# A change to a kernel

A Trainium2 kernel in Tile. Each change is traced through the code before it is run; then its result is given, and at the end why.

## The reference

~~~python
import jax, jax.numpy as jnp
from jax import lax
import numpy as np
D_MODEL = 1024
BATCH = 1
SEQ = 2048
DEPTH = 1
LRU_HEADS = 16
LRU_HEAD_DIM = 64
D_LRU = LRU_HEADS * LRU_HEAD_DIM
SC_GROUPS = 8
SC_GROUP_DIM = 64
D_SC = SC_GROUPS * SC_GROUP_DIM
D_MIX = D_LRU + D_SC
D_IN = 2 * D_LRU + 3 * D_SC
LRU_CONV_WIDTH = 4
SC_CONV_WIDTH = 3
RG_C = 8.0
D_FF = 3 * D_MODEL
FFN_CONV_WIDTH = 3
EPS = 1e-6
kernel_name = "hymba_style_rglru_shortconv_convffn"
def rms_norm(x, g):
    xf = x.astype(jnp.float32)
    y = xf * lax.rsqrt(jnp.mean(xf * xf, axis=-1, keepdims=True) + EPS)
    return (y * g.astype(jnp.float32)).astype(x.dtype)
def causal_dwconv(x, w):
    k_width = w.shape[0]
    s = x.shape[1]
    xp = jnp.pad(x, ((0, 0), (k_width - 1, 0), (0, 0)))
    y = xp[:, 0:s] * w[0]
    for k in range(1, k_width):
        y = y + xp[:, k:k + s] * w[k]
    return y
def rg_lru(x, wa, ba, wx, bx, lam):
    bsz, s, c = x.shape
    xh = x.reshape(bsz, s, LRU_HEADS, LRU_HEAD_DIM)
    r = jax.nn.sigmoid(jnp.einsum('bshi,hij->bshj', xh, wa).reshape(bsz, s, c) + ba)
    i = jax.nn.sigmoid(jnp.einsum('bshi,hij->bshj', xh, wx).reshape(bsz, s, c) + bx)
    log_a = -RG_C * r.astype(jnp.float32) * jax.nn.softplus(-lam.astype(jnp.float32))
    a = jnp.exp(log_a)
    mult = jnp.sqrt(-jnp.expm1(2.0 * log_a))
    b = mult * (i * x).astype(jnp.float32)
    def combine(left, right):
        a1, b1 = left
        a2, b2 = right
        return a1 * a2, a2 * b1 + b2
    _, h = lax.associative_scan(combine, (a, b), axis=1)
    return h.astype(x.dtype)
def setup_inputs(seed: int = 0) -> dict:
    key = jax.random.key(seed)
    ks = jax.random.split(key, 20)
    f32 = jnp.float32
    res_scale = (2.0 * DEPTH) ** -0.5
    x = jax.random.normal(ks[0], (BATCH, SEQ, D_MODEL), f32)
    norm1_g = 1.0 + 0.02 * jax.random.normal(ks[1], (DEPTH, D_MODEL), f32)
    w_in = jax.random.normal(ks[2], (DEPTH, D_MODEL, D_IN), f32) * D_MODEL ** -0.5
    lru_conv_w = jax.random.normal(ks[3], (DEPTH, LRU_CONV_WIDTH, D_LRU), f32) * LRU_CONV_WIDTH ** -0.5
    lru_conv_b = 0.02 * jax.random.normal(ks[4], (DEPTH, D_LRU), f32)
    lru_wa = jax.random.normal(ks[5], (DEPTH, LRU_HEADS, LRU_HEAD_DIM, LRU_HEAD_DIM), f32) * LRU_HEAD_DIM ** -0.5
    lru_ba = 0.02 * jax.random.normal(ks[6], (DEPTH, D_LRU), f32)
    lru_wx = jax.random.normal(ks[7], (DEPTH, LRU_HEADS, LRU_HEAD_DIM, LRU_HEAD_DIM), f32) * LRU_HEAD_DIM ** -0.5
    lru_bx = 0.02 * jax.random.normal(ks[8], (DEPTH, D_LRU), f32)
    u = jax.random.uniform(ks[9], (DEPTH, D_LRU), f32, minval=0.9, maxval=0.999)
    a0 = u ** (1.0 / RG_C)
    lru_lambda = jnp.log(a0) - jnp.log1p(-a0)
    sc_conv_w = jax.random.normal(ks[10], (DEPTH, SC_CONV_WIDTH, D_SC), f32) * SC_CONV_WIDTH ** -0.5
    w_out = jax.random.normal(ks[11], (DEPTH, D_MIX, D_MODEL), f32) * D_MIX ** -0.5 * res_scale
    norm2_g = 1.0 + 0.02 * jax.random.normal(ks[12], (DEPTH, D_MODEL), f32)
    w_up = jax.random.normal(ks[13], (DEPTH, D_MODEL, 2 * D_FF), f32) * D_MODEL ** -0.5
    ffn_conv_w = jax.random.normal(ks[14], (DEPTH, FFN_CONV_WIDTH, 2 * D_FF), f32) * FFN_CONV_WIDTH ** -0.5
    w_down = jax.random.normal(ks[15], (DEPTH, D_FF, D_MODEL), f32) * D_FF ** -0.5 * res_scale
    final_g = 1.0 + 0.02 * jax.random.normal(ks[16], (D_MODEL,), f32)
    return {"x": x, "norm1_g": norm1_g, "w_in": w_in, "lru_conv_w": lru_conv_w,
            "lru_conv_b": lru_conv_b, "lru_wa": lru_wa, "lru_ba": lru_ba, "lru_wx": lru_wx,
            "lru_bx": lru_bx, "lru_lambda": lru_lambda, "sc_conv_w": sc_conv_w, "w_out": w_out,
            "norm2_g": norm2_g, "w_up": w_up, "ffn_conv_w": ffn_conv_w, "w_down": w_down,
            "final_g": final_g}
def reference(x, norm1_g, w_in, lru_conv_w, lru_conv_b, lru_wa, lru_ba, lru_wx, lru_bx,
              lru_lambda, sc_conv_w, w_out, norm2_g, w_up, ffn_conv_w, w_down, final_g):
    splits = [D_LRU, 2 * D_LRU, 2 * D_LRU + D_SC, 2 * D_LRU + 2 * D_SC]
    for l in range(DEPTH):
        h = rms_norm(x, norm1_g[l])
        z = jnp.einsum('bsd,de->bse', h, w_in[l])
        lru_x, lru_gate, sc_b, sc_c, sc_x = jnp.split(z, splits, axis=-1)
        lru_x = causal_dwconv(lru_x, lru_conv_w[l]) + lru_conv_b[l]
        y_lru = rg_lru(lru_x, lru_wa[l], lru_ba[l], lru_wx[l], lru_bx[l], lru_lambda[l]) \
            * jax.nn.gelu(lru_gate)
        y_sc = sc_b * causal_dwconv(sc_c * sc_x, sc_conv_w[l])
        y_mix = jnp.concatenate([y_lru, y_sc], axis=-1)
        x = x + jnp.einsum('bse,ed->bsd', y_mix, w_out[l])
        h = rms_norm(x, norm2_g[l])
        u = causal_dwconv(jnp.einsum('bsd,df->bsf', h, w_up[l]), ffn_conv_w[l])
        gate, up = jnp.split(u, 2, axis=-1)
        x = x + jnp.einsum('bsf,fd->bsd', jax.nn.gelu(gate) * up, w_down[l])
    return rms_norm(x, final_g)
_drawn_inputs = setup_inputs
def setup_inputs(seed=0):
    import zlib
    import numpy as np
    out = dict(_drawn_inputs(seed))
    spreads = {}
    factors = {'norm1_g': 3.493,
     'lru_ba': 55.859,
     'lru_bx': 57.883,
     'norm2_g': 17.363,
     'final_g': 8.176,
     'lru_conv_b': 5.713}
    for name, (base, spread) in spreads.items():
        noise = np.random.default_rng([zlib.crc32(name.encode()), seed]).standard_normal(out[name].shape)
        drawn = base * np.exp(spread * noise) if base else spread * noise
        out[name] = __import__('jax').numpy.asarray(drawn.astype(out[name].dtype))
    for name, factor in factors.items():
        out[name] = (out[name] * factor).astype(out[name].dtype)
    return out
~~~

## The kernel

This version passes the check below.

~~~python
from contextlib import ExitStack
import concourse.bass as bass
import concourse.tile as tile
from concourse import mybir
from concourse._compat import with_exitstack
F32 = mybir.dt.float32
F32R = mybir.dt.float32r
AF = mybir.ActivationFunctionType
ALU = mybir.AluOpType
P = 128
D = 1024
S = 2048
KC = D // P
T = 1024
NB = 512
NH = S // T
NLRU = 8
NSC = 4
NFF = 24
UNITS = [(u[0], int(u[1])) for u in "L0 L1 S0 L2 L3 S1 L4 L5 S2 L6 L7 S3".split()]
EPS = 1e-6
HP = 120
HW = 90
WARM = 11
NOUT = NLRU + NSC
NI = NFF // 2
W_OPS = ["W21", "W11", "W22", "W12"]
S_OPS = ["S1", "S2", "S3", "S4"]
F_OPS = ["B11", "B21", "B22", "T1", "T2", "T3", "T4"]
SWEEPS = [
    ("W11", "B11", True),
    ("S1", "T1", False),
    ("S2", "T2", True),
    ("W12", "B21", False),
    ("S3", "T3", True),
    ("S4", "B22", False),
    ("W22", "T4", True),
]
TAKEN = [
    [("11", 1, False)],
    [("12", 1, False), ("22", -1, False)],
    [("12", 1, False)],
    [("11", 1, True)],
    [("22", -1, True)],
    [("12", 1, True)],
    [("21", -1, True)],
]
PLACE = {"11": (0, 0), "12": (0, 1), "21": (1, 0), "22": (1, 1)}
O_G1, O_G2, O_GF = 0, 8, 16
O_LCW = 24
O_LCB = O_LCW + 32
O_BA = O_LCB + 8
O_BX = O_BA + 8
O_LAM = O_BX + 8
O_SCW = O_LAM + 8
O_FCW = O_SCW + 12
NPAR = O_FCW + 144
@with_exitstack
def block_kernel(
    ctx: ExitStack,
    tc: tile.TileContext,
    xT: bass.AP,
    w_in: bass.AP,
    w_gate: bass.AP,
    w_out: bass.AP,
    w_up: bass.AP,
    w_down: bass.AP,
    par: bass.AP,
    yT: bass.AP,
):
    nc = tc.nc
    ctx.enter_context(tc.manual_schedule(engines={mybir.EngineType.PE, mybir.EngineType.SP}))
    cp = ctx.enter_context(tc.tile_pool(name="cp", bufs=1))
    sb = ctx.enter_context(tc.tile_pool(name="sb", bufs=1))
    ub = ctx.enter_context(tc.tile_pool(name="ub", bufs=1))
    dr = ctx.enter_context(tc.tile_pool(name="dr", bufs=1, space=bass.MemoryType.DRAM))
    pp = ctx.enter_context(tc.tile_pool(name="pp", bufs=8, space=bass.MemoryType.PSUM))
    prm = cp.tile([P, NPAR], F32, name="prm")
    nc.sync.dma_start(prm, par)
    ones = cp.tile([P, P], F32, name="ones")
    nc.gpsimd.memset(ones, 1.0 / D)
    ones_r = cp.tile([P, P], F32R, name="ones_r")
    nc.scalar.activation(ones_r, ones, AF.Copy)
    eps = cp.tile([P, 1], F32, name="eps")
    nc.gpsimd.memset(eps, EPS)
    c8 = cp.tile([P, NLRU], F32, name="c8")
    nc8 = cp.tile([P, NLRU], F32, name="nc8")
    xl_halo = cp.tile([P, NLRU, 3], F32, name="xl_halo")
    h_last = cp.tile([P, NLRU], F32, name="h_last")
    p_halo = cp.tile([P, NSC, 2], F32, name="p_halo")
    u_halo = cp.tile([P, 2 * NFF, 2], F32, name="u_halo")
    y_d = [[dr.tile([P, T], F32, name=f"y_d{h}_{k}") for k in range(NOUT)] for h in range(NH)]
    f_d = [{o: [dr.tile([P, 2, NB], F32, name=f"f_d{h}_{o}_{k}") for k in range(NI // 2)] for o in F_OPS} for h in range(NH)]
    s_d = {o: [dr.tile([P, 2, NB], F32, name=f"s_d{o}_{k}") for k in range(NI // 2)] for o in S_OPS}
    x2_d = [[dr.tile([2, P, T], F32, name=f"x2_d{h}_{m}") for m in range(KC // 2)] for h in range(NH)]
    x3_d = [dr.tile([2, P, T], F32, name=f"x3_d{m}") for m in range(KC // 2)]
    def col(o):
        return prm[:, o : o + 1]
    def page(name, tag, bufs):
        return sb.tile([P, 2, NB], F32, name=name, tag=tag, bufs=bufs)
    def act(name):
        return page(name, "act", 28)
    def wpage(name):
        return page(name, "w", 10)
    def tmp(name):
        return page(name, "tmp", 7)
    def big(name):
        return ub.tile([P, T + 3], F32, name=name, tag="u", bufs=4)
    def raw_tile(name):
        return sb.tile([P, 6, NB], F32, name=name, tag="wr", bufs=2)
    def pst(name):
        return pp.tile([P, NB], F32, name=name, tag="ps")
    def pst2(name):
        return [pst(f"{name}_b{b}") for b in range(T // NB)]
    def flat(t):
        return t.rearrange("p a b -> p (a b)")
    def r32(ap):
        return ap.bitcast(F32R)
    def blk(b):
        return slice(b * NB, (b + 1) * NB)
    def decay_rates():
        z = cp.tile([P, NLRU], F32, name="dz")
        t = cp.tile([P, NLRU], F32, name="dt")
        e = cp.tile([P, NLRU], F32, name="de")
        s2 = cp.tile([P, NLRU], F32, name="ds2")
        lam = prm[:, O_LAM : O_LAM + NLRU]
        nc.vector.tensor_scalar(z, lam, -1.0, None, ALU.mult)
        nc.vector.tensor_tensor(z, z, lam, ALU.max)
        nc.scalar.activation(t, z, AF.Tanh, scale=1.0 / 16.0)
        nc.vector.tensor_scalar(e, t, 1.0, None, ALU.add)
        nc.vector.reciprocal(e, e)
        nc.vector.tensor_scalar(t, t, -1.0, 1.0, ALU.mult, ALU.add)
        nc.vector.tensor_tensor(e, e, t, ALU.mult)
        for _ in range(3):
            nc.vector.tensor_tensor(e, e, e, ALU.mult)
        nc.vector.tensor_scalar(t, e, 2.0, None, ALU.add)
        nc.vector.reciprocal(t, t)
        nc.vector.tensor_tensor(t, t, e, ALU.mult)
        nc.vector.tensor_tensor(s2, t, t, ALU.mult)
        nc.vector.tensor_scalar(e, s2, 1.0 / 21.0, None, ALU.mult)
        for k in range(9, 0, -1):
            nc.vector.scalar_tensor_tensor(e, e, 1.0 / (2 * k + 1), s2, ALU.add, ALU.mult)
        nc.vector.scalar_tensor_tensor(e, e, 1.0, t, ALU.add, ALU.mult)
        nc.vector.tensor_scalar(t, lam, -1.0, 0.0, ALU.mult, ALU.max)
        nc.vector.scalar_tensor_tensor(t, e, 2.0, t, ALU.mult, ALU.add)
        nc.vector.tensor_scalar(c8, t, 8.0, None, ALU.mult)
        nc.vector.tensor_scalar(nc8, t, -8.0, None, ALU.mult)
    waiting = []
    def defer(n, dst, src):
        waiting.append([n, dst, src])
    def tick():
        for w in waiting:
            w[0] -= 1
        while waiting and waiting[0][0] <= 0:
            _, dst, src = waiting.pop(0)
            nc.sync.dma_start(dst, src)
    def split(hi, lo, src):
        nc.scalar.activation(r32(hi), src, AF.Copy)
        nc.vector.tensor_tensor(r32(lo), src, hi, ALU.subtract)
    def mm3(ps, w, x, first, last):
        (whi, wlo), (xhi, xlo) = w, x
        for i, (a, b) in enumerate(((whi, xhi), (whi, xlo), (wlo, xhi))):
            nc.tensor.matmul(ps, r32(a), r32(b), start=(first and i == 0), stop=(last and i == 2))
    gate_raw = {}
    def load_parts(src, name, parts, gate=None):
        tile_ = raw_tile(f"wr_{name}")
        raw = flat(tile_)
        hi = flat(wpage(f"wh_{name}"))
        lo = flat(wpage(f"wl_{name}"))
        n = T // parts
        for i in range(parts):
            ks = slice(i * n, (i + 1) * n)
            nc.sync.dma_start(raw[:, ks], src[:, ks])
            with tc.high_priority(offset=HW):
                split(hi[:, ks], lo[:, ks], raw[:, ks])
            if gate is not None and i == 0:
                gate_raw[gate] = tile_[:, 4, : 2 * P]
                nc.sync.dma_start(gate_raw[gate], w_gate[gate])
            yield hi, lo
    def load_weights(src, name, gate=None):
        out = next(load_parts(src, name, 1, gate))
        tick()
        return out
    def wcol(hl, k):
        s = slice(k * P, (k + 1) * P)
        return hl[0][:, s], hl[1][:, s]
    def product_step(ps, w, x, first, last):
        (whi, wlo), (xhi, xlo) = w, x
        for i, (a, b) in enumerate(((whi, xhi), (whi, xlo), (wlo, xhi))):
            for t in range(T // NB):
                nc.tensor.matmul(
                    ps[t], r32(a), r32(b[:, blk(t)]), start=(first and i == 0), stop=(last and i == 2)
                )
    def product(ps, wts, acts):
        n = len(acts)
        for k in range(n):
            product_step(ps, wcol(wts, k), acts[k], k == 0, k == n - 1)
    def add_square(acc, src, first, name, eng):
        if first:
            nc.scalar.activation(acc, src, AF.Square)
        else:
            sq = flat(tmp(f"sq_{name}"))[:, : src.shape[-1]]
            nc.scalar.activation(sq, src, AF.Square)
            eng.tensor_tensor(acc, acc, sq, ALU.add)
    def mean_split(acc, name):
        n = acc.shape[-1]
        hi = flat(tmp(f"rh_{name}"))[:, :n]
        lo = flat(tmp(f"rl_{name}"))[:, :n]
        with tc.high_priority(offset=HP):
            split(hi, lo, acc)
        return hi, lo
    def inv_rms(acc, name, parts=None):
        n = acc.shape[-1]
        terms = parts or mean_split(acc, name)
        pss = [pst(f"ms_{name}_{t}") for t in range(0, n, NB)]
        for i, x in enumerate(terms):
            for b, p in enumerate(pss):
                nc.tensor.matmul(p, ones_r, r32(x[:, blk(b)]), start=i == 0, stop=i == len(terms) - 1)
        with tc.high_priority(offset=HP):
            y = flat(tmp(f"ry_{name}"))[:, :n]
            for b, p in enumerate(pss):
                nc.scalar.activation(y[:, blk(b)], p, AF.Abs_reciprocal_sqrt, bias=eps)
                nc.vector.scalar_tensor_tensor(acc[:, blk(b)], p, EPS, y[:, blk(b)], ALU.add, ALU.mult)
            nc.vector.scalar_tensor_tensor(acc, acc, -0.5, y, ALU.mult, ALU.mult)
            nc.vector.scalar_tensor_tensor(acc, acc, 1.5, y, ALU.add, ALU.mult)
        return acc
    def with_halo(name, n, half, store):
        t = big(name)
        if half == 0:
            nc.gpsimd.memset(t[:, 0:n], 0.0)
        else:
            nc.gpsimd.tensor_copy(t[:, 0:n], store)
        return t
    def keep_halo(t, n, half, store):
        if half < NH - 1:
            nc.gpsimd.tensor_copy(store, t[:, T : T + n])
    def conv(dst, src, taps, o_w, bias=None):
        last = taps - 1
        if bias is None:
            nc.scalar.activation(dst, src[:, last : last + T], AF.Copy, scale=col(o_w + last))
        else:
            nc.scalar.activation(dst, src[:, last : last + T], AF.Identity, scale=col(o_w + last), bias=bias)
        for k in range(last - 1, -1, -1):
            nc.vector.scalar_tensor_tensor(dst, src[:, k : k + T], col(o_w + k), dst, ALU.mult, ALU.add)
    def lru_conv(c, half, ps, rs):
        xl = with_halo(f"xl{half}_{c}", 3, half, xl_halo[:, c, :])
        evac(xl[:, 3 : 3 + T], ps, rs)
        keep_halo(xl, 3, half, xl_halo[:, c, :])
        cv = flat(act(f"cv{half}_{c}"))
        conv(cv, xl, 4, O_LCW + 4 * c, bias=col(O_LCB + c))
        xc = (flat(act(f"xch{half}_{c}")), flat(act(f"xcl{half}_{c}")))
        split(xc[0], xc[1], cv)
        return xc, cv
    def lru_gate(c, half, ps, rs):
        g = flat(act(f"g{half}_{c}"))
        evac(g, ps, rs)
        return g
    def gate_weights(c, half):
        raw = gate_raw[c]
        gw = flat(act(f"gw{half}_{c}"))
        hi, lo = gw[:, 0 : 2 * P], gw[:, 2 * P : 4 * P]
        with tc.high_priority(offset=HW):
            split(hi, lo, raw)
        return hi, lo
    def lru_gates(c, half, xc, gw):
        pss = []
        for g, name in enumerate("ri"):
            ps = pst2(f"z{name}{half}_{c}")
            product_step(ps, wcol(gw, g), xc, True, True)
            pss.append(ps)
        return pss
    def lru_scan(c, half, cv, g, ps_r, ps_i):
        n = f"{half}_{c}"
        r, i, a = (flat(act(f"{x}{n}")) for x in "ria")
        with tc.high_priority(offset=HP):
            for dst, ps, o in ((r, ps_r, O_BA), (i, ps_i, O_BX)):
                for b, p in enumerate(ps):
                    nc.scalar.activation(dst[:, blk(b)], p, AF.Sigmoid, bias=col(o + c))
        nc.vector.tensor_tensor(i, i, cv, ALU.mult)
        m = cv
        nc.scalar.activation(a, r, AF.Exp, scale=nc8[:, c : c + 1])
        nc.scalar.activation(m, r, AF.Tanh, scale=c8[:, c : c + 1])
        nc.scalar.activation(r, a, AF.Square)
        nc.vector.scalar_tensor_tensor(m, r, 1.0, m, ALU.add, ALU.mult)
        nc.scalar.activation(m, m, AF.Sqrt)
        nc.vector.tensor_tensor(i, i, m, ALU.mult)
        h = r
        init = 0.0 if half == 0 else h_last[:, c : c + 1]
        nc.vector.tensor_tensor_scan(h, a, i, init, ALU.mult, ALU.add)
        if half < NH - 1:
            nc.gpsimd.tensor_copy(h_last[:, c : c + 1], h[:, T - 1 : T])
        nc.scalar.activation(g, g, AF.Gelu_apprx_tanh)
        nc.vector.tensor_tensor(h, g, h, ALU.mult)
        return h
    def in_product(o, half, acts):
        ps = pst2(f"zin{half}_{o}")
        product(ps, load_weights(w_in[o], f"in{half}_{o}", o - NLRU if NLRU <= o < 2 * NLRU else None), acts)
        return ps
    def evac(dst, ps, rs):
        with tc.high_priority(offset=HP):
            for b, p in enumerate(ps):
                nc.vector.tensor_tensor(dst[:, blk(b)], p, rs[:, blk(b)], ALU.mult)
    def sc_first(s, half, acts, rs, ps):
        cc = flat(act(f"cc{half}_{s}"))
        evac(cc, ps, rs)
        ps = in_product(24 + s, half, acts)
        pr = with_halo(f"pr{half}_{s}", 2, half, p_halo[:, s, :])
        evac(pr[:, 2 : 2 + T], ps, rs)
        nc.vector.tensor_tensor(pr[:, 2 : 2 + T], pr[:, 2 : 2 + T], cc, ALU.mult)
        keep_halo(pr, 2, half, p_halo[:, s, :])
        return pr
    def sc_second(s, half, acts, rs, pr):
        ps = in_product(16 + s, half, acts)
        sbt = flat(act(f"sb{half}_{s}"))
        evac(sbt, ps, rs)
        cv = flat(act(f"sv{half}_{s}"))
        conv(cv, pr, 3, O_SCW + 3 * s)
        nc.vector.tensor_tensor(cv, cv, sbt, ALU.mult)
        return cv
    def x_prep(half, k, parts=1):
        x = (flat(act(f"x{half}_{k}")) if half == 0 else big(f"x{half}_{k}"))[:, :T]
        hi = flat(act(f"xh{half}_{k}"))
        lo = flat(act(f"xl{half}_{k}"))
        g = col(O_G1 + k)
        n = T // parts
        for i in range(parts):
            ts = slice(i * n, (i + 1) * n)
            nc.sync.dma_start(x[:, ts], xT[k, :, half * T + i * n : half * T + (i + 1) * n])
            nc.scalar.activation(r32(hi[:, ts]), x[:, ts], AF.Copy, scale=g)
            nc.vector.scalar_tensor_tensor(r32(lo[:, ts]), x[:, ts], g, hi[:, ts], ALU.mult, ALU.subtract)
        return hi, lo, x
    def x_square(half, k, acc, x):
        add_square(acc, x, k == 0, f"a{half}_{k}", nc.vector)
    def first_product(unit):
        kind, c = unit
        return c if kind == "L" else 20 + c
    def in_phase(half, acts, acc, between):
        if half == 0:
            acts = []
            loads = [load_parts(w_in[o], f"in{half}_{o}", KC // 2, g) for o, g in ((0, None), (NLRU, 0))]
            wts = [None, None]
            pss = [pst2(f"zin{half}_{o}") for o in (0, NLRU)]
            xs = []
            for k in range(KC):
                for i, ld in enumerate(loads):
                    wts[i] = next(ld, wts[i])
                hi, lo, x = x_prep(half, k, 2 if k == 0 else 1)
                acts.append((hi, lo))
                xs.append(x)
                for ps, wt in zip(pss, wts):
                    product_step(ps, wcol(wt, k), acts[k], k == 0, k == KC - 1)
            for k in range(KC):
                x_square(half, k, acc, xs[k])
        else:
            pss = [in_product(o, half, acts) for o in (0, NLRU)]
        parts = mean_split(acc, f"a{half}")
        gw = gate_weights(0, half)
        ps_2 = in_product(1, half, acts) if half == 0 else None
        rs = inv_rms(acc, f"a{half}", parts)
        xc, cv = lru_conv(0, half, pss[0], rs)
        if half == 0:
            decay_rates()
        cur = (xc, cv, lru_gate(0, half, pss[1], rs))
        ps_n = None
        for n, (kind, c) in enumerate(UNITS):
            nxt = UNITS[n + 1] if n + 1 < len(UNITS) else None
            if kind == "L":
                if len(cur) < 3:
                    cur = (*cur, lru_gate(c, half, in_product(NLRU + c, half, acts), rs))
                xc, cv, g = cur
                ps_n = ps_2 or in_product(first_product(nxt), half, acts)
                ps_2 = None
                ps_g = in_product(NLRU + nxt[1], half, acts) if n == 0 else None
                if n > 0:
                    gw = gate_weights(c, half)
                gates = lru_gates(c, half, xc, gw)
                if nxt[0] == "L":
                    cur = lru_conv(nxt[1], half, ps_n, rs)
                    if ps_g is not None:
                        cur = (*cur, lru_gate(nxt[1], half, ps_g, rs))
                y = lru_scan(c, half, cv, g, *gates)
            else:
                pr = sc_first(c, half, acts, rs, ps_n)
                y = sc_second(c, half, acts, rs, pr)
                if nxt is not None:
                    ps_n = in_product(first_product(nxt), half, acts)
                    cur = lru_conv(nxt[1], half, ps_n, rs)
            defer(4, y_d[half][n], y)
            between(n)
    def load_k2(src, spilled, t, k, name, ypage):
        raw = raw_tile(f"wr_{name}_{k}")
        w = raw[:, 0:4, :].rearrange("p (k a) c -> p k (a c)", k=2)
        nc.sync.dma_start(w, src[k : k + 2].rearrange("k p m -> p k m"))
        for i in range(2):
            nc.sync.dma_start(raw[:, 4 + i, :], spilled[k + i][:, blk(t)])
        tick()
        out = []
        for i in range(2):
            hi = flat(wpage(f"wh_{name}_{k + i}"))
            lo = flat(wpage(f"wl_{name}_{k + i}"))
            yb = ypage(f"yb_{name}_{k + i}")
            with tc.high_priority(offset=HW):
                split(yb[:, 0, :], yb[:, 1, :], raw[:, 4 + i, :])
                split(hi, lo, w[:, i, :])
            out.append(((hi, lo), yb))
        return out
    def project(half, nk, src, spilled, name, residual, done, beside, late=None, last_k=0):
        step = 0
        for t in range(T // NB):
            pss = [pst(f"{name}{half}_{t}_{i}") for i in range(KC)]
            fin = last_k if t == T // NB - 1 else 0
            held = []
            res = None
            def steps(k, wt, yb, ms):
                for m in ms:
                    mm3(pss[m], wcol(wt, m), (yb[:, 0, :], yb[:, 1, :]), k == 0, k == nk - 1)
            wts = None
            for k in range(nk):
                if k % 2 == 0:
                    wts = load_k2(src, spilled, t, k, f"{name}{half}_{t}", act if last_k else wpage)
                wt, yb = wts[k % 2]
                if k == nk - 4:
                    res = [residual(t, i) for i in range(KC // 2)]
                if t > 0 and late is not None and k < 3:
                    if k == 2:
                        late()
                    steps(k, wt, yb, range(KC - 1))
                    held.append((k, wt, yb))
                    if k == 2:
                        for h in held:
                            steps(*h, (KC - 1,))
                        held = []
                elif k >= nk - fin:
                    held.append((k, wt, yb))
                else:
                    steps(k, wt, yb, range(KC))
                beside(step)
                step += 1
            for i in range(KC // 2):
                for m in (2 * i, 2 * i + 1) if held else ():
                    for h in held:
                        steps(*h, (m,))
                    with tc.high_priority(offset=HP):
                        nc.vector.tensor_tensor(res[i][:, m % 2, :], pss[m], res[i][:, m % 2, :], ALU.add)
                    done(t, i, res[i], m % 2)
                if not held:
                    with tc.high_priority(offset=HP):
                        for m in range(2):
                            nc.vector.tensor_tensor(res[i][:, m, :], pss[2 * i + m], res[i][:, m, :], ALU.add)
                    done(t, i, res[i], None)
    def add_squares(acc, t, i, r, name):
        a = acc[:, blk(t)]
        sq = tmp(f"sq_{name}_{t}_{i}")
        nc.scalar.activation(flat(sq), flat(r), AF.Square)
        if i == 0:
            nc.vector.tensor_tensor(a, sq[:, 0, :], sq[:, 1, :], ALU.add)
        else:
            nc.vector.tensor_tensor(a, a, sq[:, 0, :], ALU.add)
            nc.vector.tensor_tensor(a, a, sq[:, 1, :], ALU.add)
    def res_page(name):
        return ub.tile([P, 2, NB], F32, name=name, tag="u", bufs=4)
    def x_residual(half):
        def get(t, i):
            r = res_page(f"xr{half}_{t}_{i}")
            o = half * T + t * NB
            nc.sync.dma_start(r, xT[2 * i : 2 * i + 2, :, o : o + NB].rearrange("m p c -> p m c"))
            return r
        return get
    def x2_residual(half, alloc):
        def get(t, i):
            r = alloc(f"x2r{half}_{t}_{i}")
            nc.sync.dma_start(r, x2_d[half][i][:, :, blk(t)].rearrange("m p c -> p m c"))
            return r
        return get
    def store_pair(dst, t, r):
        defer(1, dst[:, :, blk(t)].rearrange("m p c -> p m c"), r)
    def h_prep(half, k, rs):
        a = big(f"ha{half}_{k}")[:, :T]
        b = big(f"hb{half}_{k}")[:, :T]
        for t, kk in ((a, k), (b, k + 4)):
            nc.sync.dma_start(t, x2_d[half][kk // 2][kk % 2])
            nc.vector.scalar_tensor_tensor(t, t, col(O_G2 + kk), rs, ALU.mult, ALU.mult)
        c = flat(tmp(f"hc{half}_{k}"))
        q = flat(tmp(f"hq{half}_{k}"))[:, :NB]
        t0, t1 = blk(0), blk(1)
        nc.vector.tensor_tensor(c[:, t0], a[:, t0], a[:, t1], ALU.subtract)
        nc.vector.scalar_tensor_tensor(c[:, t1], c[:, t0], -1.0, b[:, t1], ALU.mult, ALU.subtract)
        nc.vector.tensor_tensor(a[:, t1], b[:, t1], a[:, t1], ALU.subtract)
        nc.vector.scalar_tensor_tensor(q, c[:, t1], -1.0, b[:, t0], ALU.mult, ALU.subtract)
        out = {}
        for t, names in ((a, ("B11", "T3")), (b, ("B21", "B22")), (c, ("T1", "T2"))):
            hi, lo = act(f"hh{names[0]}{half}_{k}"), act(f"hl{names[0]}{half}_{k}")
            split(flat(hi), flat(lo), t)
            for i, n in enumerate(names):
                out[n] = (hi[:, i, :], lo[:, i, :])
        t4 = act(f"ht{half}_{k}")
        split(t4[:, 0, :], t4[:, 1, :], q)
        out["T4"] = (t4[:, 0, :], t4[:, 1, :])
        return out
    def up_weights(half, j):
        n = f"up{half}_{j}"
        raw = raw_tile(f"wr_{n}")
        for dst, ch in ((raw[:, 1:4:2, :], j), (raw[:, 0:3:2, :], NFF + j)):
            nc.sync.dma_start(dst, w_up[ch].rearrange("p (h c) -> p h c", h=2))
        tick()
        def two(lo_i, hi_i, name):
            src = raw[:, lo_i : hi_i + 1 : hi_i - lo_i, :]
            hi, lo = wpage(f"wh{name}_{n}"), wpage(f"wl{name}_{n}")
            split(hi, lo, src)
            return [(hi[:, i, :], lo[:, i, :]) for i in range(2)]
        def add(o, a, b):
            nc.vector.tensor_tensor(raw[:, o, :], raw[:, a, :], raw[:, b, :], ALU.add)
        add(4, 2, 0)
        w11, s1 = two(1, 4, "a")
        add(5, 4, 1)
        w12, s2 = two(3, 5, "b")
        add(1, 1, 0)
        s3, w22 = two(1, 2, "c")
        add(0, 5, 3)
        d = wpage(f"whd_{n}")
        split(d[:, 0, :], d[:, 1, :], raw[:, 0, :])
        return {"W11": w11, "W12": w12, "W22": w22, "S1": s1, "S2": s2, "S3": s3, "S4": (d[:, 0, :], d[:, 1, :])}
    class Pair:
        def __init__(self, half, j, hs, wt):
            self.half, self.j, self.hs, self.wt = half, j, hs, wt
            self.x, self.a, self.c = None, None, None
        def run(self, ps, w, x, first, last):
            hi, lo = self.wt[w]
            for k in range(4):
                s = slice(k * P, (k + 1) * P)
                f, l = first and k == 0, last and k == 3
                for i, (p, o) in enumerate(((hi, 0), (hi, 1), (lo, 0))):
                    nc.tensor.matmul(
                        ps,
                        r32(p[:, s]),
                        r32(self.hs[k][x][o]),
                        start=f and i == 0,
                        stop=l and i == 2,
                        skip_group_check=True,
                    )
        def copy(self, dst):
            with tc.high_priority(offset=HP):
                nc.scalar.activation(dst, self.x, AF.Copy)
        def add(self, dst, ps):
            with tc.high_priority(offset=HP):
                nc.vector.tensor_tensor(dst, ps, dst, ALU.add)
        def begin(self):
            n = f"{self.half}_{self.j}"
            self.ug = with_halo(f"ug{n}", 2, self.half, u_halo[:, self.j, :])
            self.un = with_halo(f"un{n}", 2, self.half, u_halo[:, NFF + self.j, :])
            self.g = [self.ug[:, 2 + b * NB : 2 + (b + 1) * NB] for b in range(2)]
            self.n = [self.un[:, 2 + b * NB : 2 + (b + 1) * NB] for b in range(2)]
            self.x = pst(f"zx{n}")
            self.run(self.x, "W11", "B11", True, False)
            self.copy(self.g[0])
        def sum1(self):
            self.c = pst(f"zc{self.half}_{self.j}")
            self.run(self.c, "S1", "T1", True, False)
        def second(self):
            a = pst(f"za{self.half}_{self.j}")
            self.run(a, "W12", "B21", True, True)
            self.add(self.g[0], a)
        def middle(self, between):
            self.run(self.x, "S2", "T2", False, False)
            self.copy(self.g[1])
            between()
            self.run(self.x, "S3", "T3", False, False)
            self.copy(self.n[1])
            self.add(self.n[1], self.c)
        def fourth(self):
            self.run(self.x, "W22", "T4", False, True)
            self.copy(self.n[0])
            keep_halo(self.un, 2, self.half, u_halo[:, NFF + self.j, :])
        def end(self):
            self.run(self.c, "S4", "B22", False, True)
            self.add(self.g[1], self.c)
            keep_halo(self.ug, 2, self.half, u_halo[:, self.j, :])
    even = []
    def up_rest(half, j, ug, un):
        cg, cu = flat(tmp(f"cg{half}_{j}")), flat(tmp(f"cu{half}_{j}"))
        conv(cu, un, 3, O_FCW + 3 * (NFF + j))
        conv(cg, ug, 3, O_FCW + 3 * j)
        nc.scalar.activation(cg, cg, AF.Gelu_apprx_tanh)
        nc.vector.scalar_tensor_tensor(cu, cg, -1.0, cu, ALU.mult, ALU.mult)
        when = 1 if j < NFF - 2 else 3
        i = j // 2
        def put(op, src):
            defer(when, f_d[half][op][i // 2][:, i % 2, :], src)
        t0, t1 = blk(0), blk(1)
        if j % 2 == 0:
            put("B11", cu[:, t0])
            even.append(cu)
            return
        a, b, c, d = even.pop(), cu, cg, flat(tmp(f"tt{half}_{j}"))
        put("B21", b[:, t0])
        put("B22", b[:, t1])
        nc.vector.tensor_tensor(c[:, t0], a[:, t0], a[:, t1], ALU.subtract)
        nc.vector.tensor_tensor(d[:, t0], b[:, t1], a[:, t1], ALU.subtract)
        nc.vector.scalar_tensor_tensor(c[:, t1], c[:, t0], -1.0, b[:, t1], ALU.mult, ALU.subtract)
        nc.vector.scalar_tensor_tensor(d[:, t1], c[:, t1], -1.0, b[:, t0], ALU.mult, ALU.subtract)
        put("T1", c[:, t0])
        put("T2", c[:, t1])
        put("T3", d[:, t0])
        put("T4", d[:, t1])
    def up_phase(half, hs, between):
        wts = [up_weights(half, 0), up_weights(half, 1)]
        cur = Pair(half, 0, hs, wts[0])
        cur.begin()
        cur.sum1()
        for j in range(NFF):
            if j + 2 < NFF:
                wts.append(up_weights(half, j + 2))
            nxt = Pair(half, j + 1, hs, wts[j + 1]) if j + 1 < NFF else None
            if nxt is None:
                cur.middle(cur.sum1)
                cur.second()
                cur.fourth()
            else:
                cur.middle(cur.second)
                nxt.begin()
                cur.fourth()
                if j + 2 < NFF:
                    nxt.sum1()
            cur.end()
            up_rest(half, j, cur.ug, cur.un)
            cur = nxt
            between(j)
    def down_sums(i):
        a, b, c = tmp(f"sa{i}"), tmp(f"sb{i}"), tmp(f"sc{i}")
        for o, dst in zip(W_OPS, (a[:, 0, :], a[:, 1, :], b[:, 0, :], b[:, 1, :])):
            nc.sync.dma_start(dst, w_down[W_OPS.index(o), i // 2].rearrange("p (k c) -> p k c", k=2)[:, i % 2, :])
        add = nc.vector.tensor_tensor
        add(c[:, 0, :], a[:, 0, :], b[:, 0, :], ALU.add)
        add(c[:, 1, :], c[:, 0, :], a[:, 1, :], ALU.add)
        add(a[:, 0, :], a[:, 0, :], a[:, 1, :], ALU.add)
        add(b[:, 1, :], c[:, 1, :], b[:, 1, :], ALU.add)
        for o, src in zip(S_OPS, (c[:, 0, :], c[:, 1, :], a[:, 0, :], b[:, 1, :])):
            defer(3, s_d[o][i // 2][:, i % 2, :], src)
    def sweeps(half, wsrc, fsrc, ni, name, residual, done, beside, tail=0):
        keep = None
        res = {}
        step = 0
        for s, (wo, fo, on_x) in enumerate(SWEEPS):
            if s == 0:
                xs = [pst(f"{name}x{half}_{m}") for m in range(4)]
            ps = xs if on_x else [pst(f"{name}y{half}_{s}_{m}") for m in range(4)]
            first, last = s == 0 or not on_x, s == len(SWEEPS) - 1
            held = []
            def mm(ms, wt, ft, i, k):
                for m in ms:
                    c = slice(m * P, (m + 1) * P)
                    w = (wt[0][:, k, c], wt[1][:, k, c])
                    for n, (p, x) in enumerate(((w[0], ft[0]), (w[0], ft[1]), (w[1], ft[0]))):
                        nc.tensor.matmul(
                            ps[m],
                            r32(p),
                            r32(x[:, k, :]),
                            start=first and i == 0 and n == 0,
                            stop=(last or not on_x) and i == ni - 1 and n == 2,
                            skip_group_check=True,
                        )
            for i2 in range(ni // 2):
                raw = raw_tile(f"wr_{name}{half}_{s}_{i2}")
                nc.sync.dma_start(raw[:, 0:2, :], wsrc(wo, i2))
                nc.sync.dma_start(raw[:, 2:4, :], fsrc[fo][i2])
                tick()
                parts = []
                with tc.high_priority(offset=HW):
                    for o, n in ((0, "w"), (2, "f")):
                        hi, lo = wpage(f"{n}h_{name}{half}_{s}_{i2}"), wpage(f"{n}l_{name}{half}_{s}_{i2}")
                        split(hi, lo, raw[:, o : o + 2, :])
                        parts.append((hi, lo))
                if i2 == 1:
                    for key, _, _ in TAKEN[s]:
                        if key not in res:
                            res[key] = [residual(key, p) for p in range(2)]
                for k in range(2):
                    if last and 2 * i2 + k >= ni - tail:
                        held.append((*parts, 2 * i2 + k, k))
                    else:
                        mm(range(4), *parts, 2 * i2 + k, k)
                beside(step)
                step += 1
            for m in range(4):
                for h in held:
                    mm((m,), *h)
                for key, sign, final in TAKEN[s]:
                    r = res[key][m // 2][:, m % 2, :]
                    with tc.high_priority(offset=HP):
                        nc.vector.tensor_tensor(r, r, ps[m], ALU.add if sign > 0 else ALU.subtract)
                    if final:
                        done(key, m, res[key][m // 2])
    def nothing(_):
        pass
    warm = pst("warm")
    for i in range(WARM):
        nc.tensor.matmul(warm[:, :P], ones, ones, start=True, stop=True)
    def acc_tile(name):
        return flat(tmp(f"ss_{name}"))
    ss1 = [None, None]
    ss2 = [None, None]
    ss1[0] = acc_tile("a0")
    in_phase(0, None, ss1[0], down_sums)
    x1 = []
    ss1[1] = acc_tile("a1")
    ss2[0] = acc_tile("b0")
    def x1_beside(s):
        if s in (4, 5, 6, 7, 16, 17, 18, 19):
            hi, lo, x = x_prep(1, len(x1))
            x_square(1, len(x1), ss1[1], x)
            x1.append((hi, lo))
    def out_done(half):
        def done(t, i, r, part):
            store_pair(x2_d[half][i], t, r)
            add_squares(ss2[half], t, i, r, f"b{half}")
        return done
    project(0, NOUT, w_out, y_d[0], "o", x_residual(0), out_done(0), x1_beside)
    rs2 = [[], []]
    def late_mean(acc, name, out, first):
        held = []
        def between(n):
            if n == first:
                held.append(mean_split(acc, name))
            elif n == first + 1:
                out.append(inv_rms(acc, name, held[0]))
        return between
    in_phase(1, x1, ss1[1], late_mean(ss2[0], "b0", rs2[0], 1))
    hs = [[], []]
    ss2[1] = acc_tile("b1")
    def h_beside(half, at):
        def beside(s):
            if s in at:
                hs[half].append(h_prep(half, len(hs[half]), rs2[half][0]))
        return beside
    project(1, NOUT, w_out, y_d[1], "o", x_residual(1), out_done(1), h_beside(0, (3, 6, 16, 18)))
    up_phase(0, hs[0], late_mean(ss2[1], "b1", rs2[1], 1))
    ss3 = acc_tile("c0")
    def down_w(o, i2):
        if o in W_OPS:
            return w_down[W_OPS.index(o), i2].rearrange("p (k c) -> p k c", k=2)
        return s_d[o][i2]
    def down_residual(half, alloc):
        def get(key, p):
            mh, t = PLACE[key]
            r = alloc(key, f"x2r{half}_{key}_{p}")
            nc.sync.dma_start(r, x2_d[half][2 * mh + p][:, :, blk(t)].rearrange("m p c -> p m c"))
            return r
        return get
    def down0_done(key, m, r):
        if m % 2 == 0:
            return
        mh, t = PLACE[key]
        store_pair(x3_d[2 * mh + m // 2], t, r)
        add_squares(ss3, t, 0 if key in ("11", "22") and m == 1 else 1, r, f"c0{key}{m}")
    sweeps(
        0,
        down_w,
        f_d[0],
        NI,
        "d",
        down_residual(0, lambda key, n: res_page(n) if key == "21" else act(n)),
        down0_done,
        h_beside(1, (4, 12, 25, 37)),
    )
    rs3 = []
    up_phase(1, hs[1], late_mean(ss3, "c0", rs3, 1))
    def scaled(ap, m, rs):
        nc.vector.scalar_tensor_tensor(ap, ap, col(O_GF + m), rs, ALU.mult, ALU.mult)
    accl = [flat(tmp(f"ss_l{t}"))[:, :NB] for t in range(2)]
    kept = {}
    terms = []
    def down1_beside(s):
        if s >= 4 and s % 4 == 0 and s // 4 <= KC // 2:
            i = s // 4 - 1
            for m in range(2):
                t = act(f"fx{i}_{m}")
                nc.sync.dma_start(flat(t), x3_d[i][m])
                scaled(flat(t), 2 * i + m, rs3[0])
                defer(1, yT[2 * i + m, :, 0:T], flat(t))
        if s == 6 * (NI // 2) + 1:
            finish_block(1, inv_rms(accl[1], "l1"))
    def finish_block(t, rs):
        for key in ("12", "22") if t else ("11", "21"):
            mh = PLACE[key][0]
            for p, r in enumerate(kept[key]):
                for m in range(2):
                    scaled(r[:, m, :], 4 * mh + 2 * p + m, rs)
                c = 4 * mh + 2 * p
                o = T + t * NB
                defer(1, yT[c : c + 2, :, o : o + NB].rearrange("m p c -> p m c"), r)
    def down1_done(key, m, r):
        t = PLACE[key][1]
        if m % 2 == 0:
            kept.setdefault(key, []).append(r)
        with tc.high_priority(offset=HP if key == "21" else 0):
            if key == "21" and m == 3:
                sq = flat(tmp("sq_last"))[:, :NB]
                nc.scalar.activation(sq, r[:, 1, :], AF.Square)
                terms.extend(mean_split(sq, "l2"))
                return
            add_square(accl[t], r[:, m % 2, :], key in ("11", "22") and m == 0, f"l{key}_{m}", nc.vector)
            if key == "21" and m == 2:
                terms.extend(mean_split(accl[0], "l0"))
    sweeps(1, down_w, f_d[1], NI, "d", down_residual(1, lambda key, n: act(n)), down1_done, down1_beside, tail=4)
    finish_block(0, inv_rms(accl[0], "l0", terms))
    tick()
def _cols(a):
    import numpy as np
    a = np.asarray(a)
    return a.reshape(-1, P).T
def _taps(a):
    import numpy as np
    a = np.asarray(a)
    k, c = a.shape
    return a.reshape(k, c // P, P).transpose(2, 1, 0).reshape(P, -1)
def _arrange(i):
    import numpy as np
    f = {k: np.asarray(v) for k, v in i.items()}
    x = f["x"]
    out = {}
    out["xT"] = x[0].T.reshape(KC, P, S)
    out["w_in"] = f["w_in"][0].reshape(KC, P, 28, P).transpose(2, 1, 0, 3).reshape(28, P, D)
    wg = np.zeros((NLRU, P, 2, P), x.dtype)
    for g, name in enumerate(("lru_wa", "lru_wx")):
        w = f[name][0].reshape(NLRU, 2, 64, 64)
        wg[:, 0:64, g, 0:64] = w[:, 0]
        wg[:, 64:128, g, 64:128] = w[:, 1]
    out["w_gate"] = wg.reshape(NLRU, P, 2 * P)
    w = f["w_out"][0].reshape(NOUT, P, D)
    out["w_out"] = w[[c if kind == "L" else NLRU + c for kind, c in UNITS]]
    w = f["w_down"][0].reshape(NI // 2, 2, 2, P, 2, NB)
    out["w_down"] = np.stack(
        [w[:, :, kh, :, mh].transpose(0, 2, 1, 3).reshape(NI // 2, P, T) for mh, kh in ((1, 0), (0, 0), (1, 1), (0, 1))]
    )
    out["w_up"] = f["w_up"][0].reshape(KC, P, 2 * NFF, P).transpose(2, 1, 0, 3).reshape(2 * NFF, P, D)
    out["par"] = np.concatenate(
        [
            _cols(f["norm1_g"][0]),
            _cols(f["norm2_g"][0]),
            _cols(f["final_g"]),
            _taps(f["lru_conv_w"][0]),
            _cols(f["lru_conv_b"][0]),
            _cols(f["lru_ba"][0]),
            _cols(f["lru_bx"][0]),
            _cols(f["lru_lambda"][0]),
            _taps(f["sc_conv_w"][0]),
            _taps(f["ffn_conv_w"][0]),
        ],
        axis=1,
    )
    return {k: np.ascontiguousarray(v) for k, v in out.items()}
_INS = ["xT", "w_in", "w_gate", "w_out", "w_up", "w_down", "par"]
def kernel(**inputs):
    import numpy as np
    import concourse.bacc as bacc
    from concourse.bass_utils import run_bass_kernel_spmd
    nc = bacc.Bacc("TRN2", target_bir_lowering=False, num_devices=1, dynamic_dma_scratch_size=1024)
    arranged = _arrange(inputs)
    arrays, args = {}, []
    for name in _INS:
        a = arranged[name]
        arrays[f"in_{name}"] = a
        args.append(nc.dram_tensor(f"in_{name}", a.shape, mybir.dt.from_np(a.dtype), kind="ExternalInput").ap())
    args.append(nc.dram_tensor("out_yT", (KC, P, S), F32, kind="ExternalOutput").ap())
    with tile.TileContext(nc) as tc:
        block_kernel(tc, *args)
    r = run_bass_kernel_spmd(nc, [arrays], core_ids=[0])
    y = r.results[0]["out_yT"]
    return np.ascontiguousarray(y.reshape(D, S).T).reshape(1, S, D)
~~~

## The check

Each version is built for the chip and then run in the instruction-level simulator with its race detector on. The run must end, and the outputs must be finite and agree with the reference within bounds. A version can fail by a data race, a semaphore race, a deadlock, NaN or inf, wrong values, a read of memory that it has not written, or a refusal by the build. The simulator fills memory that was never written with NaN and refuses most reads of bytes that still belong to an earlier tile. Tile gives a tile its slot at its first write; tiles of one tag take their slots in the order in which the code first writes them, while other ready work may be reordered; a deadlock over slots is found when the kernel is built.

## Change 1, to the kernel above

~~~diff
--- before.py
+++ after.py
@@ -104,8 +104,8 @@
         return page(name, "w", 10)
     def tmp(name):
         return page(name, "tmp", 7)
-    def big(name):
-        return ub.tile([P, T + 3], F32, name=name, tag="u", bufs=4)
+    def big(name, side):
+        return ub.tile([P, T + 3], F32, name=name, tag="ab"[side], bufs=2)
     def raw_tile(name):
         return sb.tile([P, 6, NB], F32, name=name, tag="wr", bufs=2)
     def pst(name):
@@ -224,8 +224,8 @@
             nc.vector.scalar_tensor_tensor(acc, acc, -0.5, y, ALU.mult, ALU.mult)
             nc.vector.scalar_tensor_tensor(acc, acc, 1.5, y, ALU.add, ALU.mult)
         return acc
-    def with_halo(name, n, half, store):
-        t = big(name)
+    def with_halo(name, n, half, store, side):
+        t = big(name, side)
         if half == 0:
             nc.gpsimd.memset(t[:, 0:n], 0.0)
         else:
@@ -243,7 +243,7 @@
         for k in range(last - 1, -1, -1):
             nc.vector.scalar_tensor_tensor(dst, src[:, k : k + T], col(o_w + k), dst, ALU.mult, ALU.add)
     def lru_conv(c, half, ps, rs):
-        xl = with_halo(f"xl{half}_{c}", 3, half, xl_halo[:, c, :])
+        xl = with_halo(f"xl{half}_{c}", 3, half, xl_halo[:, c, :], c % 2)
         evac(xl[:, 3 : 3 + T], ps, rs)
         keep_halo(xl, 3, half, xl_halo[:, c, :])
         cv = flat(act(f"cv{half}_{c}"))
@@ -304,7 +304,7 @@
         cc = flat(act(f"cc{half}_{s}"))
         evac(cc, ps, rs)
         ps = in_product(24 + s, half, acts)
-        pr = with_halo(f"pr{half}_{s}", 2, half, p_halo[:, s, :])
+        pr = with_halo(f"pr{half}_{s}", 2, half, p_halo[:, s, :], 0)
         evac(pr[:, 2 : 2 + T], ps, rs)
         nc.vector.tensor_tensor(pr[:, 2 : 2 + T], pr[:, 2 : 2 + T], cc, ALU.mult)
         keep_halo(pr, 2, half, p_halo[:, s, :])
@@ -318,7 +318,7 @@
         nc.vector.tensor_tensor(cv, cv, sbt, ALU.mult)
         return cv
     def x_prep(half, k, parts=1):
-        x = (flat(act(f"x{half}_{k}")) if half == 0 else big(f"x{half}_{k}"))[:, :T]
+        x = (flat(act(f"x{half}_{k}")) if half == 0 else big(f"x{half}_{k}", k % 2))[:, :T]
         hi = flat(act(f"xh{half}_{k}"))
         lo = flat(act(f"xl{half}_{k}"))
         g = col(O_G1 + k)
@@ -457,11 +457,11 @@
         else:
             nc.vector.tensor_tensor(a, a, sq[:, 0, :], ALU.add)
             nc.vector.tensor_tensor(a, a, sq[:, 1, :], ALU.add)
-    def res_page(name):
-        return ub.tile([P, 2, NB], F32, name=name, tag="u", bufs=4)
+    def res_page(name, side):
+        return ub.tile([P, 2, NB], F32, name=name, tag="ab"[side], bufs=2)
     def x_residual(half):
         def get(t, i):
-            r = res_page(f"xr{half}_{t}_{i}")
+            r = res_page(f"xr{half}_{t}_{i}", i % 2)
             o = half * T + t * NB
             nc.sync.dma_start(r, xT[2 * i : 2 * i + 2, :, o : o + NB].rearrange("m p c -> p m c"))
             return r
@@ -472,11 +472,11 @@
             nc.sync.dma_start(r, x2_d[half][i][:, :, blk(t)].rearrange("m p c -> p m c"))
             return r
         return get
-    def store_pair(dst, t, r):
-        defer(1, dst[:, :, blk(t)].rearrange("m p c -> p m c"), r)
+    def store_pair(dst, t, r, when=1):
+        defer(when, dst[:, :, blk(t)].rearrange("m p c -> p m c"), r)
     def h_prep(half, k, rs):
-        a = big(f"ha{half}_{k}")[:, :T]
-        b = big(f"hb{half}_{k}")[:, :T]
+        a = big(f"ha{half}_{k}", 0)[:, :T]
+        b = big(f"hb{half}_{k}", 0)[:, :T]
         for t, kk in ((a, k), (b, k + 4)):
             nc.sync.dma_start(t, x2_d[half][kk // 2][kk % 2])
             nc.vector.scalar_tensor_tensor(t, t, col(O_G2 + kk), rs, ALU.mult, ALU.mult)
@@ -546,8 +546,8 @@
                 nc.vector.tensor_tensor(dst, ps, dst, ALU.add)
         def begin(self):
             n = f"{self.half}_{self.j}"
-            self.ug = with_halo(f"ug{n}", 2, self.half, u_halo[:, self.j, :])
-            self.un = with_halo(f"un{n}", 2, self.half, u_halo[:, NFF + self.j, :])
+            self.ug = with_halo(f"ug{n}", 2, self.half, u_halo[:, self.j, :], 0)
+            self.un = with_halo(f"un{n}", 2, self.half, u_halo[:, NFF + self.j, :], 1)
             self.g = [self.ug[:, 2 + b * NB : 2 + (b + 1) * NB] for b in range(2)]
             self.n = [self.un[:, 2 + b * NB : 2 + (b + 1) * NB] for b in range(2)]
             self.x = pst(f"zx{n}")
@@ -582,7 +582,7 @@
         conv(cg, ug, 3, O_FCW + 3 * j)
         nc.scalar.activation(cg, cg, AF.Gelu_apprx_tanh)
         nc.vector.scalar_tensor_tensor(cu, cg, -1.0, cu, ALU.mult, ALU.mult)
-        when = 1 if j < NFF - 2 else 3
+        when = {NFF - 2: 3, NFF - 1: 6}.get(j, 1)
         i = j // 2
         def put(op, src):
             defer(when, f_d[half][op][i // 2][:, i % 2, :], src)
@@ -636,6 +636,13 @@
         add(b[:, 1, :], c[:, 1, :], b[:, 1, :], ALU.add)
         for o, src in zip(S_OPS, (c[:, 0, :], c[:, 1, :], a[:, 0, :], b[:, 1, :])):
             defer(3, s_d[o][i // 2][:, i % 2, :], src)
+    def sums_at(first, i0, also=None):
+        def between(n):
+            if also is not None:
+                also(n)
+            if first <= n < first + NI // 2:
+                down_sums(i0 + n - first)
+        return between
     def sweeps(half, wsrc, fsrc, ni, name, residual, done, beside, tail=0):
         keep = None
         res = {}
@@ -700,7 +707,7 @@
     ss1 = [None, None]
     ss2 = [None, None]
     ss1[0] = acc_tile("a0")
-    in_phase(0, None, ss1[0], down_sums)
+    in_phase(0, None, ss1[0], sums_at(3, 0))
     x1 = []
     ss1[1] = acc_tile("a1")
     ss2[0] = acc_tile("b0")
@@ -724,7 +731,7 @@
             elif n == first + 1:
                 out.append(inv_rms(acc, name, held[0]))
         return between
-    in_phase(1, x1, ss1[1], late_mean(ss2[0], "b0", rs2[0], 1))
+    in_phase(1, x1, ss1[1], sums_at(3, NI // 2, late_mean(ss2[0], "b0", rs2[0], 1)))
     hs = [[], []]
     ss2[1] = acc_tile("b1")
     def h_beside(half, at):
@@ -750,7 +757,7 @@
         if m % 2 == 0:
             return
         mh, t = PLACE[key]
-        store_pair(x3_d[2 * mh + m // 2], t, r)
+        store_pair(x3_d[2 * mh + m // 2], t, r, 2 if key == "21" else 4)
         add_squares(ss3, t, 0 if key in ("11", "22") and m == 1 else 1, r, f"c0{key}{m}")
     sweeps(
         0,
@@ -758,9 +765,9 @@
         f_d[0],
         NI,
         "d",
-        down_residual(0, lambda key, n: res_page(n) if key == "21" else act(n)),
+        down_residual(0, lambda key, n: res_page(n, "21 12".split().index(key)) if key in ("21", "12") else act(n)),
         down0_done,
-        h_beside(1, (4, 12, 25, 37)),
+        h_beside(1, (4, 12, 25, 34)),
     )
     rs3 = []
     up_phase(1, hs[1], late_mean(ss3, "c0", rs3, 1))
@@ -787,7 +794,7 @@
                     scaled(r[:, m, :], 4 * mh + 2 * p + m, rs)
                 c = 4 * mh + 2 * p
                 o = T + t * NB
-                defer(1, yT[c : c + 2, :, o : o + NB].rearrange("m p c -> p m c"), r)
+                defer(4, yT[c : c + 2, :, o : o + NB].rearrange("m p c -> p m c"), r)
     def down1_done(key, m, r):
         t = PLACE[key][1]
         if m % 2 == 0:
@@ -803,7 +810,8 @@
                 terms.extend(mean_split(accl[0], "l0"))
     sweeps(1, down_w, f_d[1], NI, "d", down_residual(1, lambda key, n: act(n)), down1_done, down1_beside, tail=4)
     finish_block(0, inv_rms(accl[0], "l0", terms))
-    tick()
+    while waiting:
+        tick()
 def _cols(a):
     import numpy as np
     a = np.asarray(a)
~~~

### Trace

1. The diff by hunk.
- `big(name, side)`: tag "u" (4 slots) becomes tags "a" and "b" (2 slots each) in `ub`.
- `with_halo`, `lru_conv`, `sc_first`, `x_prep`: pass a side (`c % 2`, 0, `k % 2`).
- `res_page`, `x_residual`: sides `i % 2`.
- `store_pair`: gains `when`.
- `h_prep`: both tiles on "a".
- `Pair.begin`: ug on "a", un on "b".
- `up_rest`: `when` is 3 for j=22, 6 for j=23, else 1.
- `sums_at`: `down_sums` split over both in_phases; touches tmp (7) and `s_d`.
- `down0_done`: defers 2 for "21", 4 otherwise.
- `down_residual(0)`: "12" moves from act to "b"; "21" goes to "a". Last h_prep moves from step 37 to 34.
- `finish_block`: defers 4; the tail drains `waiting`.

2. Names and space. Callers of `big` are `with_halo`, `x_prep` and `h_prep`, all with a side; `res_page` is called from `x_residual` and the lambda, both with one. Both tags contain a [P, T+3] tile, so each is 2 slots of 4108 B, padded to 4128 B: the same four slots as before. The `"21 12".split().index(key)` gives 0 and 1.

3. Is every `s_d` page written? NI//2 = 6. Half 0 at n=3..8 makes i=0..5; half 1 at n=3..8 makes i=6..11. All 12 exist before sweep 1 of `sweeps(0, ...)`. Closed.

4. Can the tmp slots lock the SP queue? SP runs in program order, and a, b, c of each `down_sums` stay held until their deferred stores are issued. Each `in_product` ticks once. Ticks per unit from n=3: 2, 2, 3, 2, 2, 3, 2, 2, 2. The y_d store with 4 stands ahead of the sums in the FIFO, so sums leave on the fourth tick after their unit.
   Half 1 holds a1 (rs) and b0 (rs2[0]), leaving 5. The n=1,2 split terms and ry fall to PE, ACT and DVE work without later SP help.
   - n=3: a, b, c, leaving 2.
   - n=4: a, b take 2 on SP; c is first written by DVE and waits.
   - Set 3 leaves on the second tick of n=5, before `between(5)`; three slots go to c4, a5, b5.
   - Set 4 leaves on the first tick of n=6: c5, a6, b6.
   - Set 5 leaves on the second tick of n=7: c6, a7, b7.
   - Set 6 leaves on the second tick of n=8: c7, a8, b8.
   - Sets 7 and 8 leave in n=9 and n=10.

   SP's own tile writes always find their slots already promised by stores earlier on SP. The c adds sit on DVE, which is not manually scheduled, so other ready splits can go ahead of them. Half 0 holds only a0, leaving one slot more. No cycle.

5. Do two slots on "a" suffice in in_phase? Order on "a": xl0, pr0, xl2, pr1, xl4, pr2, xl6, pr3; on "b": xl1, xl3, xl5, xl7. Each is freed by `conv`, `keep_halo` and evacuations, none behind a later tile of the same tag. Closes.

6. project(0): steps 4..7 take x on a,b,a,b; step 8 takes four residuals a,b,a,b once the x tiles are squared. Their stores leave at the first load of t=1, before steps 16..19. After t=1 the stores leave on the first tick of in_phase(1), ahead of xl0. Closed by `tick()` in `load_weights`.

7. project(1): does h_prep with two "a" tiles stall? Step 3 takes both; step 6 waits until the splits of a and b are done. Those write act tiles, of which at most y10 and y11 are still held, and y stores leave within four ticks. Step 8 wants two "a" and two "b", again after splits only. Steps 16 and 18 follow the t=0 residual stores, issued at step 12. Step 20 follows the splits of 18. Four h_preps use 4×7 = 28 act tiles, exactly the pool, with nothing else in it by then.

8. up_phase: ug0/un0, ug1/un1 fill both tags. begin(2) comes in trip j=1, after `up_rest(0)` has emitted the convs reading ug0 and un0. Last trip: no begin. The project(1) residual stores leave on the ticks of the two opening `up_weights`.

9. Late f_d stores. No tick comes in j=22 or 23. Sweep ticks: step 0 issues j=21, step 2 issues B11 of j=22, step 5 issues j=23. B11 page 5 is read at step 5 and has only i=10,11 from j=20 and j=22: written by then. T1 page 5 is read at step 11, after j=23's store at step 5. Every read follows its write in program order.
   Tmp at step 4: rs2[1], cu23, cg23, tt23, plus hc and hq, which is 6 of 7; ss3 is first written after sweep 3. At up_rest(23), tt23 may wait for the j=21 stores, issued at step 0. Closed. For half 1, fx stores pushed at step 4 wait behind the j=23 entries one tick and leave at step 5.

10. sweeps(0): act and "a"/"b". Residual "11" takes 2 act at step 1, "22" 2 act and "12" 2 "b" at step 7. h_preps at 4, 12, 25, 34 bring their own act tiles, residuals not counted, to 7, 14, 21, 28.
   Does the last one deadlock, since 28 needs both residuals gone? "11" is final after step 23, so its stores leave at tick 27. "22" is final after step 29, stores at ticks 30..33, leaving at 33. Step 34's h_prep follows. All 28 can be placed.
   "21" takes both "a" slots at step 37: SP waits for ha3 and hb3, freed by splits that need only those act tiles. Had h_prep stayed at step 37, `beside` would follow the residual DMAs, with both "a" slots held until after step 41; the move to 34 avoids that.
   "12" stores leave at tick 39. "21" is pushed with 2 after step 41 and leaves at the second `up_weights` tick, before `cur.begin()` writes ug0. Every tile remains held until its store reads it.

11. sweeps(1) tail. `finish_block(1` is pushed at step 37 with 4 and leaves at tick 41. Act holds 8 residuals and at most 8 fx, below 28. `finish_block(0` pushes 4 after the last tick; `while waiting: tick()` drains to zero. All of yT is written.

12. Data ordering. Moved stores and loads go through Tile's dependence tracking by program order, and no read moved ahead of its write. The Trainium skill's DMA page says the completion semaphore is what orders two DMAs; these pairs (f_d, s_d, x3_d) each have write then read in program order, so Tile emits that wait. No operand changes engine or memory kind.

13. Weighing. No fault was found. The riskiest access is the act demand of the fourth h_prep(1) at step 34 and its "a" slots before the "21" pages at 37; the `defer` of 4 for "22", issued at tick 33, closes it. Next is the tmp count in in_phase(1), closed by the tick count of step 4. The forecast is a pass.

Verdict before the run: it passes the check (chance of passing: 87 in 100).

### Result

The version passed the check. It also gave the right result on a Trainium2 chip.

## Why change 1 passed

A near version produced NaN or inf:

~~~text
NonfiniteError: f_d0_B11_5_114 has 65536 nan elements, 50%
~~~

From that version to this one:

~~~diff
--- before.py
+++ after.py
@@ -583,5 +583,5 @@
         nc.scalar.activation(cg, cg, AF.Gelu_apprx_tanh)
         nc.vector.scalar_tensor_tensor(cu, cg, -1.0, cu, ALU.mult, ALU.mult)
-        when = 1 if j < NFF - 2 else 6
+        when = {NFF - 2: 3, NFF - 1: 6}.get(j, 1)
         i = j // 2
         def put(op, src):
@@ -811,5 +811,6 @@
     sweeps(1, down_w, f_d[1], NI, "d", down_residual(1, lambda key, n: act(n)), down1_done, down1_beside, tail=4)
     finish_block(0, inv_rms(accl[0], "l0", terms))
-    tick()
+    while waiting:
+        tick()
 def _cols(a):
     import numpy as np
~~~

The weakest place is the last half page of `f_d[0]["B11"]`. `load` and store both sit in program order on SP, and in `sweeps` the load `nc.sync.dma_start(raw[:, 2:4, :], fsrc[fo][i2])` stands before `tick()`. No tick comes in trips j=22 and j=23, since `up_weights` is called only while `j + 2 < NFF`. So the sweep's own ticks issue those stores.

In the passing version `when` is 3 for j=22: its B11 store leaves at the third tick, step 2. Page 5 (i=10 and 11, from j=20 and j=22) is loaded at step 5. j=23 stores nothing to B11; its 6 issues at step 5, and its first reader, T1 page 5, is loaded at step 11.

The near version gave j=22 a 6 as well. Its store then left at the tick of step 5, just after that step's load. i=11 fills `[:, 1, :]`: 128 × 512 = 65536 elements, half of the page's 131072. That is the message's `f_d0_B11_5_114`, 65536 elements, 50%. The second hunk mends a separate fault that this message does not name: `finish_block(0, ...)` defers its stores by 4, so a single closing `tick()` would leave them unissued and part of `yT` unwritten. Tile orders accesses as the code writes them, so a read placed before the write gets no wait for it. The deciding rule comes from the code; the NaN comes from the checker's fill. The near version on a chip: not run.

The trace in hindsight. The forecast was right. Step 9 decided it: it put j=22's B11 store at step 2, before page 5's load at step 5, and j=23's at step 5, before T1's at step 11; the near run's message confirms that margin.

Step 8 is false in "leave on the ticks of the two opening `up_weights`": all four t=1 stores carry `when=1`, nothing stands ahead of them, and the first of those two ticks issues all.

The pass settles the open doubts of steps 4 and 10 as far as a build and simulator run can: the tmp slots and the 28 act tiles do not deadlock. No step rested on left-out lines.

To carry over. When a deferred DRAM store's tick count changes, count the ticks left after its last producer and check that the store is issued before the load of that page, noting whether the loop loads before or after it ticks.
